# Evacuating the down-projection accumulators through work tiles, with the residual add deferred to the work queue

A Trainium2 kernel in Tile, reviewed for correctness before it was run.

## The reference

~~~python
import jax, jax.numpy as jnp
from jax import lax
import numpy as np
D_MODEL = 2048
BATCH = 1
SEQ = 256
DEPTH = 1
GRID_W = 64
PLE_DIM = 256
D_ATTN = D_MODEL // 2
D_CONV = D_MODEL - D_ATTN
N_HEADS = 8
HEAD_DIM = D_ATTN // N_HEADS
N_CONV_GROUPS = 8
CONV_W = 3
WIN_ROWS_MAX = 8
WIN_COLS = 16
D_FF = 5632
RMS_EPS = 1e-6
D_IN = 3 * D_ATTN + 3 * D_CONV
kernel_name = 'hybrid_natten_shortconv_macaron_block'
def _rmsnorm(x, g):
    x32 = x.astype(jnp.float32)
    y = x32 * lax.rsqrt(jnp.mean(x32 * x32, axis=-1, keepdims=True) + RMS_EPS)
    return (y * g.astype(jnp.float32)).astype(x.dtype)
def _group_rmsnorm(x, g, n_groups):
    b, s, c = x.shape
    xg = x.reshape(b, s, n_groups, c // n_groups).astype(jnp.float32)
    y = xg * lax.rsqrt(jnp.mean(xg * xg, axis=-1, keepdims=True) + RMS_EPS)
    return (y.reshape(b, s, c) * g.astype(jnp.float32)).astype(x.dtype)
def _swiglu(x, wg, wu, wd):
    return (jax.nn.silu(x @ wg) * (x @ wu)) @ wd
def _neighbourhood_attention(q, k, v, rpb):
    b, s, h, dh = q.shape
    rows = s // GRID_W
    kr = min(WIN_ROWS_MAX, rows)
    r = jnp.arange(rows)
    row_start = jnp.clip(r - kr // 2, 0, rows - kr)
    row_idx = row_start[:, None] + jnp.arange(kr)[None, :]
    c = jnp.arange(GRID_W)
    col_start = jnp.clip(c - WIN_COLS // 2, 0, GRID_W - WIN_COLS)
    in_win = (c[None, :] >= col_start[:, None]) & (c[None, :] < col_start[:, None] + WIN_COLS)
    qg = q.reshape(b, rows, GRID_W, h, dh)
    kg = k.reshape(b, rows, GRID_W, h, dh)[:, row_idx]
    vg = v.reshape(b, rows, GRID_W, h, dh)[:, row_idx]
    scores = jnp.einsum('brqhd,brkwhd->bhrqkw', qg, kg).astype(jnp.float32) * (dh ** -0.5)
    rel_r = row_idx - r[:, None]
    rel_c = jnp.clip(c[None, :] - c[:, None], -(WIN_COLS - 1), WIN_COLS - 1)
    bias = rpb[:, rel_r[:, None, :, None] + (WIN_ROWS_MAX - 1),
               rel_c[None, :, None, :] + (WIN_COLS - 1)]
    scores = scores + bias.astype(jnp.float32)[None]
    scores = jnp.where(in_win[:, None, :], scores, -1e30)
    probs = jax.nn.softmax(scores, axis=(-2, -1))
    out = jnp.einsum('bhrqkw,brkwhd->brqhd', probs.astype(v.dtype), vg)
    return out.reshape(b, s, h * dh)
def _short_conv(u, w, bias):
    s = u.shape[1]
    pad = CONV_W // 2
    up = jnp.pad(u, ((0, 0), (pad, CONV_W - 1 - pad), (0, 0)))
    y = up[:, 0:s] * w[0]
    for j in range(1, CONV_W):
        y = y + up[:, j:j + s] * w[j]
    return y + bias
def setup_inputs(seed: int = 0) -> dict:
    key = jax.random.key(seed)
    ks = jax.random.split(key, 24)
    f32 = jnp.float32
    def nrm(k, shape, scale):
        return jax.random.normal(k, shape, f32) * scale
    def gain(k, shape):
        return 1.0 + 0.02 * jax.random.normal(k, shape, f32)
    L, D = DEPTH, D_MODEL
    return {
        'x': nrm(ks[0], (BATCH, SEQ, D), 1.0),
        'p': nrm(ks[1], (DEPTH, BATCH, SEQ, PLE_DIM), 1.0),
        'ffn1_norm': gain(ks[2], (L, D)),
        'ffn1_wg': nrm(ks[3], (L, D, D_FF), D ** -0.5),
        'ffn1_wu': nrm(ks[4], (L, D, D_FF), D ** -0.5),
        'ffn1_wd': nrm(ks[5], (L, D_FF, D), D_FF ** -0.5),
        'mix_norm': gain(ks[6], (L, D)),
        'w_in': nrm(ks[7], (L, D, D_IN), D ** -0.5),
        'rpb': nrm(ks[8], (L, N_HEADS, 2 * WIN_ROWS_MAX - 1, 2 * WIN_COLS - 1), 0.1),
        'conv_w': nrm(ks[9], (L, CONV_W, D_CONV), CONV_W ** -0.5),
        'conv_b': nrm(ks[10], (L, D_CONV), 0.01),
        'attn_out_norm': gain(ks[11], (L, D_ATTN)),
        'conv_out_norm': gain(ks[12], (L, D_CONV)),
        'w_out': nrm(ks[13], (L, D_ATTN + D_CONV, D), (D_ATTN + D_CONV) ** -0.5),
        'ffn2_norm': gain(ks[14], (L, D)),
        'ffn2_wg': nrm(ks[15], (L, D, D_FF), D ** -0.5),
        'ffn2_wu': nrm(ks[16], (L, D, D_FF), D ** -0.5),
        'ffn2_wd': nrm(ks[17], (L, D_FF, D), D_FF ** -0.5),
        'ple_norm': gain(ks[18], (L, D)),
        'ple_w_gate': nrm(ks[19], (L, D, D), D ** -0.5),
        'ple_w_proj': nrm(ks[20], (L, PLE_DIM, D), PLE_DIM ** -0.5),
        'final_norm': gain(ks[21], (D,)),
    }
def reference(x, p, ffn1_norm, ffn1_wg, ffn1_wu, ffn1_wd, mix_norm, w_in, rpb, conv_w, conv_b,
              attn_out_norm, conv_out_norm, w_out, ffn2_norm, ffn2_wg, ffn2_wu, ffn2_wd,
              ple_norm, ple_w_gate, ple_w_proj, final_norm):
    b, s, _ = x.shape
    splits = [D_ATTN, 2 * D_ATTN, 3 * D_ATTN, 3 * D_ATTN + D_CONV, 3 * D_ATTN + 2 * D_CONV]
    h = x
    for i in range(DEPTH):
        h = h + 0.5 * _swiglu(_rmsnorm(h, ffn1_norm[i]), ffn1_wg[i], ffn1_wu[i], ffn1_wd[i])
        a = _rmsnorm(h, mix_norm[i])
        z = a @ w_in[i]
        q, k, v, gate_b, gate_c, u = jnp.split(z, splits, axis=-1)
        q = q.reshape(b, s, N_HEADS, HEAD_DIM)
        k = k.reshape(b, s, N_HEADS, HEAD_DIM)
        v = v.reshape(b, s, N_HEADS, HEAD_DIM)
        y_attn = _neighbourhood_attention(q, k, v, rpb[i])
        y_conv = gate_b * _short_conv(gate_c * u, conv_w[i], conv_b[i])
        mixed = jnp.concatenate([
            _group_rmsnorm(y_attn, attn_out_norm[i], N_HEADS),
            _group_rmsnorm(y_conv, conv_out_norm[i], N_CONV_GROUPS)], axis=-1)
        h = h + mixed @ w_out[i]
        h = h + 0.5 * _swiglu(_rmsnorm(h, ffn2_norm[i]), ffn2_wg[i], ffn2_wu[i], ffn2_wd[i])
        g = jax.nn.sigmoid(_rmsnorm(h, ple_norm[i]) @ ple_w_gate[i])
        h = h + g * (p[i] @ ple_w_proj[i])
    return _rmsnorm(h, final_norm)
_first_inputs = setup_inputs
def setup_inputs(seed=0):
    import zlib
    import numpy as np
    out = dict(_first_inputs(seed))
    spreads = {}
    factors = {'ffn1_norm': 5.02,
     'conv_b': 8.0,
     'attn_out_norm': 5.999,
     'conv_out_norm': 5.987,
     'ffn2_norm': 8.0,
     'ple_norm': 8.0,
     'final_norm': 2.763}
    for name, (base, spread) in spreads.items():
        noise = np.random.default_rng([zlib.crc32(name.encode()), seed]).standard_normal(out[name].shape)
        drawn = base * np.exp(spread * noise) if base else spread * noise
        out[name] = __import__('jax').numpy.asarray(drawn.astype(out[name].dtype))
    for name, factor in factors.items():
        out[name] = (out[name] * factor).astype(out[name].dtype)
    return out
_narrow_inputs = setup_inputs
def setup_inputs(seed=0):
    out = dict(_narrow_inputs(seed))
    wider = {'attn_out_norm': 5.97,
     'conv_out_norm': 5.98,
     'ple_norm': 12.0,
     'ple_w_gate': 3.52,
     'final_norm': 3.11}
    for name, times in wider.items():
        mean = out[name].mean()
        out[name] = (mean + times * (out[name] - mean)).astype(out[name].dtype)
    return out
_drawn_inputs = setup_inputs
def setup_inputs(seed=0):
    import zlib
    import numpy as np
    out = dict(_drawn_inputs(seed))
    spreads = {}
    factors = {}
    for name, (base, spread) in spreads.items():
        noise = np.random.default_rng([zlib.crc32(name.encode()), seed]).standard_normal(out[name].shape)
        drawn = base * np.exp(spread * noise) if base else spread * noise
        out[name] = __import__('jax').numpy.asarray(drawn.astype(out[name].dtype))
    for name, factor in factors.items():
        out[name] = (out[name] * factor).astype(out[name].dtype)
    return out
~~~

## The kernel before

This version passed the check below.

~~~python
from collections import deque
from contextlib import ExitStack
from functools import partial
from itertools import chain
import concourse.bass as bass
import concourse.tile as tile
from concourse import mybir
from concourse.masks import make_identity
from concourse._compat import with_exitstack
F32 = mybir.dt.float32
F32R = mybir.dt.float32r
BF16 = mybir.dt.bfloat16
AF = mybir.ActivationFunctionType
ALU = mybir.AluOpType
AX = mybir.AxisListType
PSUM = bass.MemoryType.PSUM
P = 128
D = 2048
DFF = 5632
KT = D // P
NC = D // 512
SEQ = 256
EPS = 1e-6
SCALE = 128.0 ** -0.5
NWARM = 9
COL = dict(ffn1=0, mix=16, ffn2=32, ple=48, attn=64, conv=72, cb=80, cw=88)
NCOL = 112
@with_exitstack
def block_kernel(ctx, tc, x, xT, pT, cols, fin, bias, mask,
                 wg1, ws1, wu1, wd1, win, wout, wg2, ws2, wu2, wd2, wpg, wpp, out):
    nc = tc.nc
    cpool = ctx.enter_context(tc.tile_pool(name="const", bufs=1))
    wpool = ctx.enter_context(tc.tile_pool(name="weights", bufs=1))
    work = ctx.enter_context(tc.tile_pool(name="work", bufs=2))
    small = ctx.enter_context(tc.tile_pool(name="small", bufs=4))
    psum = ctx.enter_context(tc.tile_pool(name="psum", bufs=2, space=PSUM))
    def act(out, in_, func=AF.Copy, **kw):
        nc.scalar.activation(out=out, in_=in_, func=func, **kw)
    stt = nc.vector.scalar_tensor_tensor
    tt = nc.vector.tensor_tensor
    def f(ap):
        return ap.bitcast(F32)
    col = cpool.tile([P, NCOL], F32, name="col")
    nc.sync.dma_start(out=col, in_=cols)
    ident = cpool.tile([P, P], F32, name="ident")
    make_identity(nc, ident)
    warm = cpool.tile([P, 1], F32, name="warm")
    nc.gpsimd.memset(warm, 1.0)
    act(warm, warm, AF.Silu)
    warm2 = work.tile([P, 512], BF16, tag="junk", name="warm2", bufs=1)
    nc.vector.memset(warm2, 0.0)
    wps = psum.tile([P, 512], F32, tag="tr", name="warm_ps")
    for i in range(NWARM):
        nc.tensor.matmul(wps, lhsT=warm2[:, 0:P], rhs=warm2, start=i == 0, stop=i == NWARM - 1)
    mhalf = cpool.tile([P, 8], F32, name="mhalf")
    nc.gpsimd.memset(mhalf, -0.5)
    h = [cpool.tile([P, D], F32, name=f"h{t}") for t in range(2)]
    aTh = [cpool.tile([P, 4, SEQ], F32R, name=f"aTh{c}") for c in range(4)]
    aTl = [cpool.tile([P, 4, SEQ], F32R, name=f"aTl{c}") for c in range(4)]
    banks = dict(wide=True, unit=0, tr=0)
    def tr_ps(name):
        banks["tr"] += 1
        tag = "pb" if banks["wide"] and banks["tr"] % 2 else "tr"
        return psum.tile([P, 512], F32, tag=tag, name=name)
    def unit_ps(name, wide=True):
        banks["unit"] += 1
        tag = "pa" if wide and banks["unit"] % 2 else "mm"
        return [psum.tile([P, 512], F32, tag=tag, name=f"{name}_{t}") for t in range(2)]
    def big(j, name):
        return (work.tile([P, 4, SEQ], F32R, tag=f"gh{j}", name=name + "h", bufs=1),
                work.tile([P, 4, SEQ], F32R, tag=f"gl{j}", name=name + "l", bufs=1))
    def wk(name):
        return work.tile([P, 512], F32, tag="wk", name=name, bufs=WK)
    WK = 10
    HELD = 6
    def raw_tile(name):
        return wpool.tile([P, 1024], F32, tag="raw", name=f"raw_{name}", bufs=6)
    def fetch(src, name):
        raw = raw_tile(name)
        nc.sync.dma_start(out=raw, in_=src)
        return raw
    def split(raw, name, parts=1):
        hi = wpool.tile([P, 1024], F32R, tag="whi", name=f"whi_{name}", bufs=HELD)
        lo = wpool.tile([P, 1024], F32R, tag="wlo", name=f"wlo_{name}", bufs=HELD)
        n = 1024 // parts
        for i in range(parts):
            sl = slice(i * n, (i + 1) * n)
            act(hi[:, sl], raw[:, sl])
            tt(out=lo[:, sl], in0=raw[:, sl], in1=f(hi[:, sl]), op=ALU.subtract)
        return hi, lo
    def mm3(ps, xh, xl, wh, wl, first, last):
        nc.tensor.matmul(ps, lhsT=xh, rhs=wh, start=first, stop=False)
        nc.tensor.matmul(ps, lhsT=xh, rhs=wl, start=False, stop=False)
        nc.tensor.matmul(ps, lhsT=xl, rhs=wh, start=False, stop=last)
    queue = deque()
    def pump(n=1):
        for _ in range(min(n, len(queue))):
            queue.popleft()()
    def products(ps, x, k, w, kk, last):
        for j in range(2):
            for t in range(2):
                tsl = slice(t * P, (t + 1) * P)
                mm3(ps[t], x[0][:, k + j, tsl], x[1][:, k + j, tsl],
                    w[0][:, j * 512:(j + 1) * 512], w[1][:, j * 512:(j + 1) * 512],
                    kk + j == 0, kk + j == last)
    def unit(w, n, name, lhs, flush_at=None):
        ps = unit_ps(name)
        ng = len(lhs)
        for g in range(ng):
            if g == flush_at:
                pump(len(queue))
            for s in range(2):
                nm = f"{name}_{g}_{s}"
                wt = split(fetch(w[n, g][:, s * 1024:(s + 1) * 1024], nm), nm)
                products(ps, lhs[g], 2 * s, wt, g * 4 + 2 * s, ng * 4 - 1)
                pump()
        return ps
    def unit_items(w, n, name, lhs, done, wide=False, early=None, late=None):
        st = {}
        ng = len(lhs)
        def prep(g, s):
            nm = f"{name}_{g}_{s}"
            src = w[n, g][:, s * 1024:(s + 1) * 1024]
            if early is not None:
                out = early(g, s, nm, src)
            else:
                out = split(fetch(src, nm), nm)
            if late is not None:
                late(g, s)
            return out
        def run(g, s, wt):
            if "ps" not in st:
                banks["wide"] = wide
                st["ps"] = unit_ps(name, wide)
            products(st["ps"], lhs[g], 2 * s, wt, g * 4 + 2 * s, ng * 4 - 1)
            due = min(1, len(queue))
            if g == ng - 1 and s == 1:
                done(st["ps"])
            pump(due)
        for g in range(ng):
            for s in range(2):
                yield 1, partial(prep, g, s), partial(run, g, s)
    def drive(items):
        bb = nc.cur_bb.bb
        first = len(bb.instructions)
        held = 0
        todo = deque()
        def run_one():
            cost, data, run = todo.popleft()
            run(data)
            return cost
        for cost, prep, run in items:
            while held + cost > HELD:
                held -= run_one()
            todo.append((cost, prep() if prep is not None else None, run))
            held += cost
        while todo:
            run_one()
        prev = {}
        for ins in list(bb.instructions)[first:]:
            e = ins.engine
            if e in prev:
                tc.add_manual_dep(ins, prev[e], mybir.DependencyInfo(
                    mybir.DependencyClass.NoSync, mybir.DependencyReason.DATA),
                    reason="program order")
            prev[e] = ins.name
    aT = list(zip(aTh, aTl))
    def split_ps(ps, hi, lo):
        act(hi, ps)
        tt(out=lo, in0=ps, in1=f(hi), op=ALU.subtract)
    stats = {}
    nslot = {}
    def square_stat(which, i, t, o=None, n=512):
        if o is None:
            o = i * 512
        if (which, t) not in stats:
            stats[which, t] = small.tile([P, 5], F32, tag=f"ss{t}", name=f"ss_{which}_{t}", bufs=2)
            nslot[which, t] = 0
        nslot[which, t] += 1
        junk = work.tile([P, 512], F32, tag="junk", name=f"junk_{which}_{i}_{t}", bufs=1)
        act(junk[:, 0:n], h[t][:, o:o + n], AF.Square, accum_out=stats[which, t][:, i:i + 1])
    def rstd_of(which, only=None):
        nm = f"{which}_{only}"
        tsel = (0, 1) if only is None else (only,)
        n = len(tsel)
        s = small.tile([P, n], F32, tag="sm", name=f"sm_{nm}")
        for i, t in enumerate(tsel):
            nc.vector.tensor_reduce(out=s[:, i:i + 1], in_=stats[which, t][:, 0:nslot[which, t]],
                                    op=ALU.add, axis=AX.X)
        s2 = small.tile([P, n], F32, tag="sm2", name=f"sm2_{nm}")
        nc.vector.tensor_scalar(out=s2, in0=s, scalar1=1.0 / D, scalar2=EPS,
                                op0=ALU.mult, op1=ALU.add)
        r = small.tile([P, n], F32, tag="rstd", name=f"rstd_{nm}", bufs=4)
        nc.gpsimd.tensor_tensor(out=r, in0=s2, in1=mhalf[:, 0:n], op=ALU.pow)
        return r
    def next_aT(which, c, p):
        ps = tr_ps(f"trh_{which}_{c}_{p}")
        for kk in range(2):
            k = p * 2 + kk
            for t in range(2):
                nc.tensor.transpose(ps[:, kk * 256 + t * P:kk * 256 + (t + 1) * P],
                                    h[t][:, c * 512 + k * P:c * 512 + (k + 1) * P], ident)
        for kk in range(2):
            k = p * 2 + kk
            g = col[:, COL[which] + c * 4 + k:COL[which] + c * 4 + k + 1]
            act(aTh[c][:, k, :], ps[:, kk * 256:(kk + 1) * 256], scale=g)
            stt(out=aTl[c][:, k, :], in0=ps[:, kk * 256:(kk + 1) * 256], scalar=g,
                in1=f(aTh[c][:, k, :]), op0=ALU.mult, op1=ALU.subtract)
            if which == "ffn2":
                keep(c, k, ps[:, kk * 256:(kk + 1) * 256], g)
    def finish_chunk(which, c):
        for p in range(2):
            queue.append(partial(next_aT, which, c, p))
        if which == "ffn2" and c < 2:
            for p in range(2):
                queue.append(partial(factors, which, c, p))
        for t in range(2):
            square_stat(which, c, t)
    xraw = {}
    full = {}
    def keep(c, k, src, g):
        p = k // 2
        if (c, p) not in full:
            full[c, p] = wk(f"a{c}_{p}")
        act(full[c, p][:, (k % 2) * SEQ:(k % 2 + 1) * SEQ], src, scale=g)
    def load_xT(c, k0, n):
        if c not in xraw:
            xraw[c] = work.tile([P, 4, SEQ], F32, tag="y", name=f"xT_{c}", bufs=2)
        raw = xraw[c]
        nc.sync.dma_start(out=raw[:, k0:k0 + n, :],
                          in_=xT[c].rearrange("p (k s) -> p k s", k=4)[:, k0:k0 + n, :])
        for k in range(k0, k0 + n):
            g = col[:, c * 4 + k:c * 4 + k + 1]
            act(aTh[c][:, k, :], raw[:, k, :], scale=g)
            stt(out=aTl[c][:, k, :], in0=raw[:, k, :], scalar=g, in1=f(aTh[c][:, k, :]),
                op0=ALU.mult, op1=ALU.subtract)
            keep(c, k, raw[:, k, :], g)
    def load_x(g):
        if g in (1, 2):
            t = g - 1
            nc.sync.dma_start(out=h[t], in_=x[t * P:(t + 1) * P, :])
            for c in range(4):
                square_stat("ffn1", c, t)
    def transpose_pair(z, p, name):
        ps = tr_ps(f"{name}_{p}")
        for kk in range(2):
            for t in range(2):
                nc.tensor.transpose(ps[:, kk * 256 + t * P:kk * 256 + (t + 1) * P],
                                    z[t][:, (p * 2 + kk) * P:(p * 2 + kk + 1) * P], ident)
        return ps.rearrange("p (k s) -> p k s", k=2)
    def pair_major(z, p, name, dst):
        hi, lo = dst
        tp = transpose_pair(z, p, name)
        split_ps(tp, hi[:, 2 * p:2 * p + 2, :], lo[:, 2 * p:2 * p + 2, :])
    SF = []
    homes = dict(ffn1=("v", "g2", "g3", "y"), ffn2=("v", "y", "g2", "g3"))
    pairs = dict(v=("vh", "vl"), y=("y", "y"), g2=("gh2", "gl2"), g3=("gh3", "gl3"))
    def factors(nm, c, p):
        if c == 0 and p == 0:
            del SF[:]
        if p == 0:
            tags = pairs[homes[nm][c]]
            SF.append([work.tile([P, 4, 2, P], F32R, tag=tags[i], name=f"{nm}s{'hl'[i]}{c}",
                                 bufs=2 if tags[i] == "y" else 1) for i in range(2)])
        sh, sl = SF[c]
        a = full.pop((c, p))
        a11, a21, a12, a22 = [a[:, i * P:(i + 1) * P] for i in range(4)]
        v = wk(f"{nm}sv{c}_{p}").rearrange("p (i s) -> p i s", i=4)
        tt(out=v[:, 0], in0=a21, in1=a22, op=ALU.subtract)
        tt(out=v[:, 2], in0=a21, in1=a11, op=ALU.subtract)
        tt(out=v[:, 1], in0=a22, in1=v[:, 2], op=ALU.subtract)
        tt(out=v[:, 3], in0=a12, in1=v[:, 1], op=ALU.subtract)
        act(sh[:, :, p], v)
        tt(out=sl[:, :, p], in0=v, in1=f(sh[:, :, p]), op=ALU.subtract)
    def aux(i, k):
        c, j = k // 2, k % 2
        return SF[c][0][:, i - 1, j, :], SF[c][1][:, i - 1, j, :]
    def quad(r, o, k):
        c, j = k // 2, (k % 2) * 2 + o
        return aTh[c][:, j, r * P:(r + 1) * P], aTl[c][:, j, r * P:(r + 1) * P]
    class Pair:
        def __init__(self, nm, w, i, gate):
            self.nm, self.w, self.i, self.gate = f"{nm}s{i}", w, i, gate
        def mm(self, q, x, w, k):
            xh, xl = x
            mm3(self.q[q], xh, xl, w[0], w[1], k == 0, k == 7)
        def prep(self, n):
            nm = f"{self.nm}_{n}"
            w = self.w[self.i]
            if n < 8:
                r = [fetch(w[n, h_], f"{nm}_{h_}") for h_ in range(2)]
                b12, b21, b11, b22 = [r[h_][:, j * 512:(j + 1) * 512]
                                      for h_ in range(2) for j in range(2)]
                tt(out=b12, in0=b12, in1=b22, op=ALU.add)
                tt(out=b11, in0=b12, in1=b11, op=ALU.add)
                tt(out=b22, in0=b11, in1=b21, op=ALU.add)
                return [split(r[h_], f"{nm}_{h_}") for h_ in range(2)]
            k0 = 2 * (n - 8)
            t1 = raw_tile(f"{nm}_t")
            nc.sync.dma_start(out=t1.rearrange("p (k c) -> p k c", k=2),
                              in_=w[k0:k0 + 2, 0, :, 0:512].rearrange("k p c -> p k c"))
            rs = [fetch(w[k0, 1], f"{nm}_0"), fetch(w[k0 + 1, 1], f"{nm}_1")]
            for d in range(2):
                sl = slice(d * 512, (d + 1) * 512)
                tt(out=t1[:, sl], in0=t1[:, sl], in1=rs[d][:, 0:512], op=ALU.add)
            us = [split(rs[d], f"{nm}_{d}") for d in range(2)]
            return us + [split(t1, f"{nm}_t")]
        def run(self, n, us):
            if n in (0, 8):
                self.q = {q: psum.tile([P, 512], F32, tag=tag, name=f"{self.nm}q{q}")
                          for q, tag in (((7, "pa"), (2, "pa"), (6, "pb"), (4, "pb")) if n == 0
                                         else ((1, "pa"), (5, "pa"), (3, "pb")))}
            def col_of(u, j):
                return [z[:, j * 512:(j + 1) * 512] for z in u]
            if n < 8:
                for q, x, h_, j in ((7, aux(3, n), 0, 0), (2, quad(0, 1, n), 0, 1),
                                    (6, aux(2, n), 1, 0), (4, quad(1, 1, n), 1, 1)):
                    self.mm(q, x, col_of(us[h_], j), n)
                if n == 7:
                    self.half()
                return
            k0 = 2 * (n - 8)
            for d in range(2):
                self.mm(1, quad(0, 0, k0 + d), col_of(us[d], 0), k0 + d)
                self.mm(3, aux(4, k0 + d), col_of(us[d], 1), k0 + d)
            for d in range(2):
                self.mm(5, aux(1, k0 + d), col_of(us[2], d), k0 + d)
            if n == 11:
                self.whole()
        def items(self):
            for n in range(12):
                yield 2 if n < 8 else 3, partial(self.prep, n), partial(self.run, n)
        def half(self):
            q = self.q
            self.c = [wk(f"{self.nm}c{i}") for i in range(4)]
            c11, c12, c21, c22 = self.c
            act(c12, q[6])
            act(c11, q[2])
            tt(out=c22, in0=q[7], in1=c12, op=ALU.add)
            tt(out=c21, in0=q[4], in1=c22, op=ALU.subtract)
        def whole(self):
            q = self.q
            c11, c12, c21, c22 = self.c
            x = wk(f"{self.nm}x")
            act(x, q[1])
            tt(out=c11, in0=c11, in1=x, op=ALU.add)
            tt(out=c21, in0=c21, in1=x, op=ALU.add)
            tt(out=x, in0=q[5], in1=x, op=ALU.subtract)
            tt(out=c22, in0=c22, in1=x, op=ALU.add)
            tt(out=c12, in0=c12, in1=x, op=ALU.add)
            tt(out=c12, in0=q[3], in1=c12, op=ALU.add)
            def silu(t):
                for z in self.c[2 * t:2 * t + 2]:
                    act(z, z, AF.Silu, scale=self.gate["rstd"][:, t:t + 1])
            queue.extend([lambda: (silu(0), silu(1)), self.after]
                         + [lambda: None] * self.gap + [self.turn])
    def swiglu(nm, nxt, wg, ws, wu, wd, first):
        gate = {}
        g0 = [wk(f"{nm}sg0_{t}") for t in range(2)]
        def gate0(early=None, late=None):
            def done(ps):
                if first:
                    for t in range(2):
                        act(g0[t], ps[t])
                gate["pg"] = g0 if first else ps
                if not first:
                    silu0()
            return unit_items(wg, 0, f"{nm}g0", aT, done, wide=first, early=early, late=late)
        def silu0():
            if first:
                gate["rstd"] = rstd_of(nm)
            for t in range(2):
                act(g0[t], gate["pg"][t], AF.Silu, scale=gate["rstd"][:, t:t + 1])
        def turned(gs, fc, dst):
            dst.append(big(fc - 1 & 1, f"{nm}g{fc}"))
            def turn(d=dst[-1]):
                for p in range(2):
                    pair_major(gs, p, f"{nm}gT{fc}", d)
            return turn
        def gated(pu, gs):
            for t in range(2):
                stt(out=gs[t], in0=pu[t], scalar=gate["rstd"][:, t:t + 1], in1=gs[t],
                    op0=ALU.mult, op1=ALU.mult)
        def up0(sets, late=None):
            def done(pu):
                if first:
                    silu0()
                gated(pu, g0)
                queue.append(turned(g0, 0, sets))
            return unit_items(wu, 0, f"{nm}u0", aT, done, late=late)
        def up_a(fc, pr, sets, late=None):
            def done(pu):
                ua = [wk(f"{nm}ua{fc}_{t}") for t in range(2)]
                for t in range(2):
                    act(ua[t], pu[t], scale=gate["rstd"][:, t:t + 1])
                pr.ua = ua
            return unit_items(wu, fc, f"{nm}u{fc}", aT, done, late=late)
        def up_b(fc, pr, sets):
            def done(pu):
                if fc == 2:
                    ub = [wk(f"{nm}ub{fc}_{t}") for t in range(2)]
                    for t in range(2):
                        act(ub[t], pu[t], scale=gate["rstd"][:, t:t + 1])
                    pr.ub = ub
                    return
                gs = [pr.c[1], pr.c[3]]
                gated(pu, gs)
                queue.append(turned(gs, fc, sets))
            return unit_items(wu, fc, f"{nm}u{fc}", aT, done)
        def pair(i):
            pr = Pair(nm, ws, i, gate)
            pr.sets = []
            pr.gap = 0 if first and i == 0 else 1
            def after_b():
                for t in range(2):
                    tt(out=pr.c[2 * t + 1], in0=pr.ub[t], in1=pr.c[2 * t + 1], op=ALU.mult)
                queue.append(turned([pr.c[1], pr.c[3]], 2, pr.sets))
            def after():
                for t in range(2):
                    tt(out=pr.c[2 * t], in0=pr.ua[t], in1=pr.c[2 * t], op=ALU.mult)
                pr.turn_a = turned([pr.c[0], pr.c[2]], 1 + 2 * i, pr.sets)
                if i == 0:
                    queue.append(after_b)
            pr.after = after
            pr.turn = lambda: pr.turn_a()
            return pr
        def ups(i, pr):
            yield from up_a(1 + 2 * i, pr, pr.sets)
            yield from up_b(2 + 2 * i, pr, pr.sets)
        class Lazy:
            def __init__(self, sets, n):
                self.sets, self.n = sets, n
            def __len__(self):
                return self.n
            def __getitem__(self, i):
                return self.sets[i]
        def down(c0, n, sets, last, wide=False):
            for c in range(4):
                def done(po, c=c):
                    for t in range(2):
                        hs = h[t][:, c * 512:(c + 1) * 512]
                        stt(out=hs, in0=po[t], scalar=0.5, in1=hs, op0=ALU.mult, op1=ALU.add)
                    if last:
                        finish_chunk(nxt, c)
                yield from unit_items(wd[:, c0:c0 + n], c, f"{nm}d{c0}_{c}", Lazy(sets, n), done,
                                      wide=wide)
        def opening(pr):
            sets = []
            if first:
                def late(g, s):
                    if s == 0:
                        load_x(g)
                        factors(nm, g // 2, g % 2)
                def later(g, s):
                    if s == 0:
                        factors(nm, 2 + g // 2, g % 2)
                yield from up0(sets, late)
                yield from up_a(1, pr, pr.sets, later)
                yield from up_b(2, pr, pr.sets)
            else:
                yield from gate0()
                yield from up0(sets)
                yield from ups(0, pr)
            yield from down(0, 1, sets, False)
        def plain_stream(prs):
            yield from opening(prs[0])
            for i in range(5):
                yield from down(1 + 2 * i, 2, prs[i].sets, i == 4, i == 4)
                if i < 4:
                    yield from ups(i + 1, prs[i + 1])
        def early(g, s, nm_, src):
            raw = raw_tile(nm_)
            m = 1 if g == 0 else 2
            for i in range(0, 2, m):
                load_xT(g, 2 * s + i, m)
                isl = slice(i * 512, (i + m) * 512)
                nc.sync.dma_start(out=raw[:, isl], in_=src[:, isl])
            out = split(raw, nm_, 2)
            return out
        def everything():
            if first:
                yield from gate0(early)
                at = [8, 10, 12, 14, 16, 18, 20, 22, 24, 26, 28, 29]
                base = 32
            else:
                queue.append(lambda: gate.update(rstd=rstd_of(nm)))
                for c in (2, 3):
                    for p in range(2):
                        queue.append(partial(factors, nm, c, p))
                at = [8, 10, 13, 16, 18, 20, 22, 24, 26, 28, 30, 32]
                base = 40
            prs = [pair(i) for i in range(5)]
            places = list(at)
            for i in range(4):
                places += [base + 32 * i + o for o in (0, 2, 4, 6, 8, 10, 12, 14, 16, 20, 24, 26)]
            u = plain_stream(prs)
            n = 0
            steps = chain.from_iterable(pr.items() for pr in prs)
            for place in places:
                while n < place:
                    yield next(u)
                    n += 1
                yield next(steps)
            yield from u
        drive(everything())
        banks["wide"] = True
    swiglu("ffn1", "mix", wg1, ws1, wu1, wd1, True)
    rstd = rstd_of("mix")
    def evict_scaled(ps, name):
        z = []
        for t in range(2):
            zt = wk(f"{name}_{t}")
            act(zt, ps[t], scale=rstd[:, t:t + 1])
            z.append(zt)
        return z
    def group_norm(y, gcol, j, slot, name):
        yn = [None, None]
        def normalise(t):
            ps = tr_ps(f"yt_{name}_{t}")
            ss = small.tile([P, 4], F32, tag="gs", name=f"gs_{name}_{t}")
            for g in range(4):
                gsl = slice(g * P, (g + 1) * P)
                nc.tensor.transpose(ps[:, gsl], y[:, g, t * P:(t + 1) * P], ident)
            junk = work.tile([P, 512], F32, tag="junk", name=f"gj_{name}_{t}", bufs=1)
            for g in range(4):
                gsl = slice(g * P, (g + 1) * P)
                act(junk[:, gsl], ps[:, gsl], AF.Square, accum_out=ss[:, g:g + 1])
            s2 = small.tile([P, 4], F32, tag="gs2", name=f"gs2_{name}_{t}")
            nc.vector.tensor_scalar(out=s2, in0=ss, scalar1=1.0 / 128, scalar2=EPS,
                                    op0=ALU.mult, op1=ALU.add)
            r = small.tile([P, 4], F32, tag="gr", name=f"gr_{name}_{t}")
            nc.gpsimd.tensor_tensor(out=r, in0=s2, in1=mhalf[:, 0:4], op=ALU.pow)
            yn[t] = wk(f"yn_{name}_{t}")
            tt(out=yn[t].rearrange("p (g c) -> p g c", g=4),
               in0=ps.rearrange("p (g c) -> p g c", g=4),
               in1=r.unsqueeze(2).broadcast_to([P, 4, P]), op=ALU.mult)
        def gained(p):
            if p == 0:
                mixed[slot] = big(j, f"m_{name}")
            mh, ml = mixed[slot]
            tp = transpose_pair(yn, p, f"yn_{name}")
            for i in range(2):
                k = p * 2 + i
                g = col[:, gcol + k:gcol + k + 1]
                act(mh[:, k, :], tp[:, i, :], scale=g)
                stt(out=ml[:, k, :], in0=tp[:, i, :], scalar=g, in1=f(mh[:, k, :]),
                    op0=ALU.mult, op1=ALU.subtract)
        def both():
            normalise(0)
            normalise(1)
        return [both, lambda: None, partial(gained, 0), partial(gained, 1)]
    msk = cpool.tile([P, 64], F32, name="msk")
    nc.sync.dma_start(out=msk, in_=mask)
    mixed = [None] * 4
    def head_major(z, j, name, dst):
        def step(p):
            if p == 0:
                dst.append(big(j, name))
            pair_major(z, p, f"{name}T", dst[0])
        queue.append(partial(step, 0))
        queue.append(partial(step, 1))
    def attention(c):
        qd, kd = [], []
        head_major(evict_scaled(unit(win, c, f"q{c}", aT), f"q{c}"), 2, f"q{c}", qd)
        head_major(evict_scaled(unit(win, 2 + c, f"k{c}", aT), f"k{c}"), 3, f"k{c}", kd)
        prob = {}
        ots = {}
        phl = {}
        y = work.tile([P, 4, SEQ], F32, tag="y", name=f"ya{c}", bufs=2)
        def scores(pr, t):
            nm = f"{c}_{pr}_{t}"
            (qh, ql), (kh, kl) = qd[0], kd[0]
            bm = work.tile([P, 512], F32, tag="bm", name=f"bm_{nm}", bufs=2)
            nc.sync.dma_start(out=bm, in_=bias[t, c * 2 + pr])
            nc.gpsimd.tensor_tensor(out=bm.rearrange("p (a b) -> p a b", b=64),
                                    in0=bm.rearrange("p (a b) -> p a b", b=64),
                                    in1=msk.unsqueeze(1).broadcast_to([P, 8, 64]),
                                    op=ALU.add)
            ps = tr_ps(f"s_{nm}")
            for i in range(2):
                hd = pr * 2 + i
                tsl = slice(t * P, (t + 1) * P)
                mm3(ps[:, i * 256:(i + 1) * 256], qh[:, hd, tsl], ql[:, hd, tsl],
                    kh[:, hd, :], kl[:, hd, :], True, True)
            s = wk(f"sc_{nm}")
            stt(out=s, in0=ps, scalar=SCALE, in1=bm, op0=ALU.mult, op1=ALU.add)
            mx = small.tile([P, 2], F32, tag="mx", name=f"mx_{nm}")
            nc.vector.tensor_reduce(out=mx, in_=s.rearrange("p (a b) -> p a b", a=2),
                                    op=ALU.max, axis=AX.X, negate=True)
            z = small.tile([P, 2], F32, tag="z", name=f"z_{nm}")
            for i in range(2):
                act(s[:, i * 256:(i + 1) * 256], s[:, i * 256:(i + 1) * 256], AF.Exp,
                    bias=mx[:, i:i + 1], accum_out=z[:, i:i + 1])
            rz = small.tile([P, 2], F32, tag="rz", name=f"rz_{nm}")
            nc.vector.reciprocal(out=rz, in_=z)
            for i in range(2):
                nc.vector.tensor_scalar_mul(s[:, i * 256:(i + 1) * 256],
                                            s[:, i * 256:(i + 1) * 256], rz[:, i:i + 1])
            prob[pr, t] = s
        def probT(hd):
            pr, i = hd // 2, hd % 2
            ps = tr_ps(f"pT_{c}_{hd}")
            for kt in range(2):
                for t in range(2):
                    nc.tensor.transpose(ps[:, kt * 256 + t * P:kt * 256 + (t + 1) * P],
                                        prob[pr, t][:, i * 256 + kt * P:i * 256 + (kt + 1) * P],
                                        ident)
            ph = work.tile([P, 512], F32R, tag="ph", name=f"ph_{c}_{hd}", bufs=2)
            pl = work.tile([P, 512], F32R, tag="pl", name=f"pl_{c}_{hd}", bufs=2)
            split_ps(ps, ph, pl)
            phl[hd] = ph, pl
        def attend(hd):
            pr, i = hd // 2, hd % 2
            if i == 0:
                ots[pr] = tr_ps(f"ot_{c}_{pr}")
            ot = ots[pr]
            ph, pl = phl[hd]
            for kt in range(2):
                ksl = slice(kt * 256, (kt + 1) * 256)
                hsl = slice(hd * P, (hd + 1) * P)
                mm3(ot[:, i * 256:(i + 1) * 256], vh[:, kt, hsl], vl[:, kt, hsl],
                    ph[:, ksl], pl[:, ksl], kt == 0, kt == 1)
            if i == 1:
                act(y[:, 2 * pr:2 * pr + 2, :], ot.rearrange("p (k s) -> p k s", k=2))
        queue.extend(partial(scores, pr, t) for pr in range(2) for t in range(2))
        pv = unit(win, 4 + c, f"v{c}", aT)
        vh = work.tile([P, 2, 512], F32R, tag="vh", name=f"vh{c}", bufs=1)
        vl = work.tile([P, 2, 512], F32R, tag="vl", name=f"vl{c}", bufs=1)
        for t in range(2):
            act(vh[:, t, :], pv[t], scale=rstd[:, t:t + 1])
            stt(out=vl[:, t, :], in0=pv[t], scalar=rstd[:, t:t + 1], in1=f(vh[:, t, :]),
                op0=ALU.mult, op1=ALU.subtract)
        queue.append(partial(probT, 0))
        for hd in range(3):
            queue.append(partial(probT, hd + 1))
            queue.append(partial(attend, hd))
        queue.append(partial(attend, 3))
        queue.extend(group_norm(y, COL["attn"] + c * 4, c, c, f"a{c}"))
    def conv(c):
        zc = evict_scaled(unit(win, 8 + c, f"c{c}", aT), f"c{c}")
        pu = unit(win, 10 + c, f"u{c}", aT)
        for t in range(2):
            stt(out=zc[t], in0=pu[t], scalar=rstd[:, t:t + 1], in1=zc[t],
                op0=ALU.mult, op1=ALU.mult)
        y = work.tile([P, 4, SEQ], F32, tag="y", name=f"yc{c}", bufs=2)
        def w(j, g):
            o = COL["cw"] + j * 8 + c * 4 + g
            return col[:, o:o + 1]
        def taps(p):
            tp = transpose_pair(zc, p, f"cu{c}")
            for i in range(2):
                g = p * 2 + i
                act(y[:, g, :], tp[:, i, :], AF.Identity, scale=w(1, g),
                    bias=col[:, COL["cb"] + c * 4 + g:COL["cb"] + c * 4 + g + 1])
                stt(out=y[:, g, 1:], in0=tp[:, i, 0:SEQ - 1], scalar=w(0, g), in1=y[:, g, 1:],
                    op0=ALU.mult, op1=ALU.add)
                stt(out=y[:, g, 0:SEQ - 1], in0=tp[:, i, 1:], scalar=w(2, g),
                    in1=y[:, g, 0:SEQ - 1], op0=ALU.mult, op1=ALU.add)
        def gate(p):
            tp = transpose_pair(zb, p, f"zb{c}")
            tt(out=y[:, 2 * p:2 * p + 2, :], in0=tp, in1=y[:, 2 * p:2 * p + 2, :], op=ALU.mult)
        queue.extend(partial(taps, p) for p in range(2))
        zb = evict_scaled(unit(win, 6 + c, f"b{c}", aT), f"b{c}")
        queue.append(lambda: (gate(0), gate(1)))
        queue.extend(group_norm(y, COL["conv"] + c * 4, 2 + c, 2 + c, f"c{c}"))
    attention(0)
    attention(1)
    conv(0)
    conv(1)
    for c in range(4):
        po = unit(wout, c, f"o{c}", mixed, flush_at=3 if c == 0 else 4)
        for t in range(2):
            hs = h[t][:, c * 512:(c + 1) * 512]
            tt(out=hs, in0=po[t], in1=hs, op=ALU.add)
        finish_chunk("ffn2", c)
    swiglu("ffn2", "ple", wg2, ws2, wu2, wd2, False)
    rstd = rstd_of("ple")
    praw = wk("praw").rearrange("p (k s) -> p k s", k=2)
    nc.sync.dma_start(out=praw, in_=pT.rearrange("p (k s) -> p k s", k=2))
    pTh = work.tile([P, 512], F32R, tag="ph", name="pTh", bufs=2).rearrange("p (k s) -> p k s", k=2)
    pTl = work.tile([P, 512], F32R, tag="pl", name="pTl", bufs=2).rearrange("p (k s) -> p k s", k=2)
    act(pTh, praw)
    tt(out=pTl, in0=praw, in1=f(pTh), op=ALU.subtract)
    gfin = [work.tile([P, 1024], F32, tag=f"gl{i}", name=f"gfin{i}", bufs=1) for i in range(2)]
    for i in range(2):
        nc.sync.dma_start(out=gfin[i], in_=fin[i].broadcast_to([P, 1024]))
    hgt = [work.tile([P, 1024], F32, tag=f"gh{i}", name=f"hg{i}", bufs=1) for i in range(4)]
    hg = [[hgt[t * 2 + c // 2][:, (c % 2) * 512:(c % 2 + 1) * 512] for c in range(4)]
          for t in range(2)]
    def ple_sig(t, i, n, pgate):
        s = wk(f"sig{i}_{t}")[:, 0:n]
        act(s, pgate, AF.Sigmoid, scale=rstd[:, t:t + 1])
        return s
    def ple_add(t, i, o, n, s, proj):
        tt(out=s, in0=s, in1=proj, op=ALU.mult)
        hs = h[t][:, o:o + n]
        tt(out=hs, in0=hs, in1=s, op=ALU.add)
        square_stat("fin", i, t, o, n)
    for c in range(4):
        hi, lo = split(fetch(wpp[c // 2][:, (c % 2) * 1024:(c % 2 + 1) * 1024], f"ppr{c}"), f"pp{c}")
        pp = [tr_ps(f"pp{c}_{t}") for t in range(2)]
        for j in range(2):
            for t in range(2):
                tsl = slice(t * P, (t + 1) * P)
                mm3(pp[t], pTh[:, j, tsl], pTl[:, j, tsl], hi[:, j * 512:(j + 1) * 512],
                    lo[:, j * 512:(j + 1) * 512], j == 0, j == 1)
        pr = []
        for t in range(2):
            w_ = wk(f"prj{c}_{t}")
            act(w_, pp[t])
            pr.append(w_)
        if c < 3:
            pg = unit(wpg, c, f"pg{c}", aT)
            for t in range(2):
                ple_add(t, c, c * 512, 512, ple_sig(t, c, 512, pg[t]), pr[t])
                nc.gpsimd.tensor_tensor(out=hg[t][c], in0=h[t][:, c * 512:(c + 1) * 512],
                                        in1=gfin[c // 2][:, (c % 2) * 512:(c % 2 + 1) * 512],
                                        op=ALU.mult)
    pg = unit_ps("pg3")
    pgb = tr_ps("pg3_b")
    late = []
    for g in range(4):
        xh, xl = aT[g]
        for s in range(2):
            hi, lo = split(fetch(wpg[3, g][:, s * 1024:(s + 1) * 1024], f"pg3r_{g}_{s}"),
                           f"pg3_{g}_{s}")
            for j in range(2):
                k = s * 2 + j
                ops = (xh[:, k], xl[:, k], hi[:, j * 512:(j + 1) * 512],
                       lo[:, j * 512:(j + 1) * 512], g * 4 + k)
                late.append(ops)
        if g == 1:
            for t in range(2):
                for a, b, c_, d, kk in late:
                    tsl = slice(t * P, (t + 1) * P)
                    if t == 0:
                        mm3(pg[0], a[:, tsl], b[:, tsl], c_, d, kk == 0, False)
                    else:
                        mm3(pg[1][:, 0:256], a[:, tsl], b[:, tsl], c_[:, 0:256], d[:, 0:256],
                            kk == 0, False)
                        mm3(pgb[:, 0:256], a[:, tsl], b[:, tsl], c_[:, 256:], d[:, 256:],
                            kk == 0, False)
            late = []
    for a, b, c_, d, kk in late:
        mm3(pg[0], a[:, 0:P], b[:, 0:P], c_, d, False, kk == 15)
    for o, dst in ((0, pg[1]), (256, pgb)):
        for a, b, c_, d, kk in late:
            mm3(dst[:, 0:256], a[:, P:], b[:, P:], c_[:, o:o + 256], d[:, o:o + 256],
                False, kk == 15)
    def finish(t):
        r = rstd_of("fin", t)
        for c in range(3):
            if c == 1:
                nc.vector.tensor_scalar_mul(hg[t][c], hg[t][c], r)
            else:
                act(hg[t][c], hg[t][c], scale=r)
            nc.sync.dma_start(out=out[t * P:(t + 1) * P, c * 512:(c + 1) * 512], in_=hg[t][c])
        stt(out=hg[t][3], in0=h[t][:, 1536:], scalar=r, in1=gfin[1][:, 512:],
            op0=ALU.mult, op1=ALU.mult)
        nc.sync.dma_start(out=out[t * P:(t + 1) * P, 1536:], in_=hg[t][3])
    ple_add(0, 3, 1536, 512, ple_sig(0, 3, 512, pg[0]), pr[0])
    sa = ple_sig(1, 3, 256, pg[1][:, 0:256])
    sb = ple_sig(1, 4, 256, pgb[:, 0:256])
    ple_add(1, 3, 1536, 256, sa, pr[1][:, 0:256])
    ple_add(1, 4, 1792, 256, sb, pr[1][:, 256:])
    finish(0)
    finish(1)
def kernel(x, p, ffn1_norm, ffn1_wg, ffn1_wu, ffn1_wd, mix_norm, w_in, rpb, conv_w, conv_b,
           attn_out_norm, conv_out_norm, w_out, ffn2_norm, ffn2_wg, ffn2_wu, ffn2_wd,
           ple_norm, ple_w_gate, ple_w_proj, final_norm):
    import numpy as np
    import concourse.bacc as bacc
    from concourse.bass_utils import run_bass_kernel_spmd
    def tiles(w):
        w = np.asarray(w)[0]
        k, n = w.shape
        return np.ascontiguousarray(
            w.reshape(k // 512, 4, P, n // 512, 512).transpose(3, 0, 2, 1, 4)
        ).reshape(n // 512, k // 512, P, 2048)
    def quads(w):
        w = np.asarray(w)[0][:, 512:]
        return np.ascontiguousarray(
            w.reshape(8, 2, P, 5, 2, 512)[:, (0, 1, 0, 1), :, :, (1, 0, 0, 1)]
            .reshape(2, 2, 8, P, 5, 512).transpose(4, 2, 0, 3, 1, 5)).reshape(5, 8, 2, P, 1024)
    def kmajor(a):
        a = np.asarray(a)
        c = a.shape[1] // 512
        return np.ascontiguousarray(
            a.T.reshape(c, 4, P, SEQ).transpose(0, 2, 1, 3)).reshape(c, P, 4 * SEQ)
    def colv(v):
        return np.asarray(v).reshape(-1, P).T
    x2 = np.asarray(x)[0]
    p2 = np.asarray(p)[0, 0]
    cols = np.ascontiguousarray(np.concatenate(
        [colv(ffn1_norm[0]), colv(mix_norm[0]), colv(ffn2_norm[0]), colv(ple_norm[0]),
         colv(attn_out_norm[0]), colv(conv_out_norm[0]), colv(conv_b[0]),
         colv(conv_w[0][0]), colv(conv_w[0][1]), colv(conv_w[0][2])], axis=1))
    s = np.arange(SEQ)
    row, cc = s // 64, s % 64
    rr = row[None, :] - row[:, None] + 7
    rc = np.clip(cc[None, :] - cc[:, None], -15, 15) + 15
    tab = np.asarray(rpb)[0][:, rr, rc]
    tab = np.ascontiguousarray(
        tab.reshape(4, 2, 2, P, SEQ).transpose(2, 0, 3, 1, 4)).reshape(2, 4, P, 512)
    c64 = np.arange(64)
    st = np.clip(c64 - 8, 0, 48)
    inwin = (c64[None, :] >= st[:, None]) & (c64[None, :] < st[:, None] + 16)
    msk = np.where(inwin, np.float32(0.0), np.float32(-1e30)).astype(np.float32)
    msk = np.ascontiguousarray(np.concatenate([msk, msk], axis=0))
    pw = np.ascontiguousarray(
        np.asarray(ple_w_proj)[0].reshape(2, P, 2, 2, 512).transpose(2, 1, 3, 0, 4)
    ).reshape(2, P, 2048)
    arrays = {
        "x": np.ascontiguousarray(x2),
        "xT": kmajor(x2),
        "pT": np.ascontiguousarray(p2.T.reshape(2, P, SEQ).transpose(1, 0, 2)).reshape(P, 512),
        "cols": cols,
        "fin": np.ascontiguousarray(np.asarray(final_norm).reshape(2, 1, 1024)),
        "bias": tab,
        "mask": msk,
        "wg1": tiles(ffn1_wg[:, :, :512]), "ws1": quads(ffn1_wg), "wu1": tiles(ffn1_wu), "wd1": tiles(ffn1_wd),
        "win": tiles(w_in), "wout": tiles(w_out),
        "wg2": tiles(ffn2_wg[:, :, :512]), "ws2": quads(ffn2_wg), "wu2": tiles(ffn2_wu), "wd2": tiles(ffn2_wd),
        "wpg": tiles(ple_w_gate), "wpp": pw,
    }
    nc = bacc.Bacc("TRN2", target_bir_lowering=False, num_devices=1)
    args = [nc.dram_tensor(f"in_{n}", a.shape, mybir.dt.from_np(a.dtype),
                           kind="ExternalInput").ap() for n, a in arrays.items()]
    args.append(nc.dram_tensor("out_0", (SEQ, D), F32, kind="ExternalOutput").ap())
    with tile.TileContext(nc) as tc:
        block_kernel(tc, *args)
    r = run_bass_kernel_spmd(nc, [{f"in_{n}": a for n, a in arrays.items()}], core_ids=[0])
    return r.results[0]["out_0"].reshape(1, SEQ, D)
~~~

## The change

Each non-final down-projection chunk used to add its PSUM result into `h` directly on the Vector engine when its matmuls ended. The new code copies the two accumulators into `wk` tiles on the Scalar engine, which frees the PSUM banks early. The half-scaled residual add then goes into the step queue and is pumped behind later matmuls. The final down projection still adds straight from PSUM, because `finish_chunk` needs the finished `h` at once.

~~~diff
--- before.py
+++ after.py
@@ -436,13 +436,20 @@
                 return self.sets[i]
         def down(c0, n, sets, last, wide=False):
             for c in range(4):
                 def done(po, c=c):
-                    for t in range(2):
-                        hs = h[t][:, c * 512:(c + 1) * 512]
-                        stt(out=hs, in0=po[t], scalar=0.5, in1=hs, op0=ALU.mult, op1=ALU.add)
+                    out = [wk(f"{nm}o{c0}_{c}_{t}") for t in range(2)] if not last else po
+                    def add():
+                        for t in range(2):
+                            hs = h[t][:, c * 512:(c + 1) * 512]
+                            stt(out=hs, in0=out[t], scalar=0.5, in1=hs, op0=ALU.mult, op1=ALU.add)
                     if last:
+                        add()
                         finish_chunk(nxt, c)
+                    else:
+                        for t in range(2):
+                            act(out[t], po[t])
+                        queue.append(add)
                 yield from unit_items(wd[:, c0:c0 + n], c, f"{nm}d{c0}_{c}", Lazy(sets, n), done,
                                       wide=wide)
         def opening(pr):
             sets = []
~~~

## The check

The check is the build for the chip, then a run in the instruction-level simulator with its race detector on. The run must end, and the outputs must be finite and agree with the reference within bounds. The ways it can end:

A. it passes
B. a data race: two accesses to the same memory (SBUF, PSUM or DRAM) that nothing orders, a PSUM bank conflict among them
C. a semaphore race: a wait that different increments can meet, or an increment or clear that is not ordered with a wait and can change what the wait sees
D. deadlock or hang: instructions wait on each other for ever, whether the build finds the cycle, the simulator stops, or the run times out
E. NaN or inf turns up in an output or on the way
F. wrong values: finite, but they differ from the reference by more than the check allows
G. a read of memory that was never written or still holds another tile's data, or an access out of bounds
H. the build refuses the kernel: no space, an operand or instruction that the hardware rules do not allow, or a check of the builder such as low-precision accumulation
I. the chip stops the program with an error

## The review, before the run

The change adds two `wk` tiles per non-final chunk and one queue entry per chunk. The risks are the ten `wk` slots and the order of work in `queue`, since `run` pops at most one entry per unit item (`due = min(1, len(queue))`). `Pair.run` pops none.

**Queue order in ffn1, first pair (least trusted).** Number the items of `plain_stream`: up0 is 0–7, up_a 8–15, up_b 16–23, `down(0, 1, ...)` 24–31, and `down(1, 2, ...)` starts at 32. Pair 0's last step is at place 29, so `whole` runs after item 28. With `gap` 0 it leaves [silu, after, turn].

Before the change:
- Item 29 pops silu.
- Item 30 pops `after`, which appends `after_b`.
- Item 31 pops turn.
- Item 32 pops `after_b`, which appends the second turn.
- Item 33 pops that turn.
- Item 34 is group 1 of the chunk and the first reader of `sets[1]`. There was no slack.

After the change, chunks end at items 25, 27, 29 and 31, and each appends an `add`:
- The first two adds are popped at 26 and 28, before `whole`.
- Item 29: `done` appends add2 and silu is popped. Queue: [after, turn, add2].
- Item 30: `after` is popped. Queue: [turn, add2, after_b].
- Item 31: add3 is appended and turn is popped. Queue: [add2, after_b, add3].
- Item 32 reads `sets[0]`, which was turned at 31, so that is fine. It pops add2.
- Item 33 pops `after_b`. `turned` runs `dst.append(big(...))`, so `sets[1]` now exists as a tile, but its writer sits behind add3.
- Item 34 calls `products(st["ps"], lhs[g], ...)` with g = 1 before its pump. It reads the hi and lo tiles of `sets[1]`, which nothing has written, and then pops add3.
- Item 35 reads them again, and only afterwards pops the turn that calls `pair_major`.

The matmuls therefore precede the writes in program order. Tile can only order the later write after the read, and the `program order` edges pin the PE order too. `big(fc - 1 & 1, ...)` gives fc=2 the tags gh1/gl1 with `bufs=1`. Those bytes were the fc=0 factor set read by `down(0, 1, ...)`. The read meets another tile's bytes or a tile with no data. There is no Python IndexError to stop it, because the list entry exists from item 33.

**ffn2, first pair.** `whole` comes before item 32, `gap` is 1, and chunks end at 33, 35, 37 and 39. `after` is popped at 33, turn at 35, `after_b` at 37 and the second turn at 40. The first reader of `sets[1]` is item 42. Safe.

**Later pairs.** The adds are drained by the first item after the down block. The second turn is queued at the end of up_b and popped at the next item, two items before its reader. Safe.

**`wk` slots (10).** In ffn1 at items 25 and 27 the live tiles are ua 2, c 4, ub 2 and out 2, which is 10. After item 28, `x` makes 9. Item 29 again reaches 10. Item 31 holds c 4, ub 2, out2 2 and out3 2, which is 10 until turn frees c11 and c21. In ffn2 items 33 and 35 peak at 10. The pool is full but not over-full, so no slot cycle is found. All ffn1 `full` and `sv` tiles are gone by then.

**PSUM.** `act(out[t], po[t])` is the only reader of the accumulators and releases them sooner. No accumulation flag changes.

**Residual adds.** `h` is loaded by `load_x` during up0, before any add. All deferred adds are popped long before the last down block, where `add()` runs before `finish_chunk`. The closure binds `c` and `out` per call. The 0.5 factor is applied once, in fp32.

A scheduler complaint at build about the unwritten tile is possible, as is NaN if the read were allowed. A refused read is the most direct result.

A 4%, B 1%, C 1%, D 9%, E 4%, F 4%, G 71%, H 5%, I 1%.

Forecast: G.

## The result

The version read memory that it had not written, or went out of bounds.

~~~text
RuntimeError: Attempt to read data for sbuf tensor ffn1g2h_1584 (id: 313) accessed memory that's potentially conflicting with
  - ffn1g0h_587 (line 70, id: 119)
~~~

## The repair

A later version passed the same check. Against the failing version:

~~~diff
--- before.py
+++ after.py
@@ -93,6 +93,7 @@
         nc.tensor.matmul(ps, lhsT=xh, rhs=wl, start=False, stop=False)
         nc.tensor.matmul(ps, lhsT=xl, rhs=wh, start=False, stop=last)
     queue = deque()
+    soon = []
     def pump(n=1):
         for _ in range(min(n, len(queue))):
             queue.popleft()()
@@ -133,6 +134,8 @@
                 banks["wide"] = wide
                 st["ps"] = unit_ps(name, wide)
             products(st["ps"], lhs[g], 2 * s, wt, g * 4 + 2 * s, ng * 4 - 1)
+            while soon:
+                soon.pop()()
             due = min(1, len(queue))
             if g == ng - 1 and s == 1:
                 done(st["ps"])
@@ -448,7 +451,7 @@
                     else:
                         for t in range(2):
                             act(out[t], po[t])
-                        queue.append(add)
+                        soon.append(add)
                 yield from unit_items(wd[:, c0:c0 + n], c, f"{nm}d{c0}_{c}", Lazy(sets, n), done,
                                       wide=wide)
         def opening(pr):
~~~

## Which parts matter

Each of these was run through the same check:

- only the part of the repair at lines 96 to 96 (from `def pump(n=1):`) of the failing version: read memory that it had not written, or went out of bounds, as before
- the repair without its part at lines 136 to 136 (from `due = min(1, len(queue))`) of the failing version: gave wrong values ("output 0 (1, 256, 2048): relative error 1.334e+00 (under 2e-2 is asked for); farthest at (0, 33, 1834): -6.280775547027588 for 11.082747459411621")
- the repair without its part at lines 451 to 451 (from `queue.append(add)`) of the failing version: read memory that it had not written, or went out of bounds, as before

## Why

The fault lies in `queue.append(add)`. That queue also carries the steps that write the second activation set of the first pair. Each `run` pops at most one entry, because of `due = min(1, len(queue))`, so every deferred add can push those steps back by one item.

Count in ffn1 over the items of `plain_stream`: up0 is 0–7, up_a 8–15, up_b 16–23, `down(0, 1, ...)` 24–31, and `down(1, 2, ...)` starts at 32. The last step of pair 0 has place 29, so `whole` runs after item 28. With `gap` 0 it queues silu, `after` and turn. The adds from items 25 and 27 are already gone by then.

- Item 29 appends the third add and pops silu.
- Item 30 pops `after`, which appends `after_b` behind that add.
- Item 31 appends the fourth add and pops turn, which writes `sets[0]`.
- Item 32 pops the third add.
- Item 33 pops `after_b`. `turned` creates the tiles of `sets[1]` through `dst.append(big(...))`, and `after_b` queues the step that fills them, behind the fourth add.
- Item 34 is group 1 of chunk 0. Its `products` reads `sets[1]`, and its `run` then pops the fourth add.
- Item 35 reads `sets[1]` again, and only then pops the turn that calls `pair_major`.

Before the change, no adds sat in the queue. `after_b` was popped at item 32 and the second turn at item 33, just ahead of the read at 34. There was no slack at all.

The message names this pair of tiles. `big(fc - 1 & 1, f"{nm}g{fc}")` gives index 1 for both fc=0 and fc=2, so `ffn1g2h` and `ffn1g0h` share tag `gh1` with `bufs=1`. The matmuls of item 34 read `ffn1g2h` before any write, while its bytes still belong to `ffn1g0h`. Tile's ordering cannot help, because the code issues the read before the write.

The repair puts the adds in a list of their own, `soon`. Each `run` of `unit_items` empties it after `products` and before `due` is computed. An add therefore runs one unit item after its chunk ends and takes no turn from `queue`. The ffn1 order is again `after_b` at item 32 and the second turn at item 33, before the read at 34. The write really precedes the read, so this is a cure and does not merely silence the check.

The part runs show what each piece does:

- Creating `soon` alone leaves the failure as it was.
- Creating and draining it, while the add still goes to `queue`, also fails as before. Changing the destination at line 451 is what removes the early read.
- Moving the adds without the drain gives wrong values, with relative error 1.334e+00, because no code then calls them and every non-final residual add is lost.

All three pieces are needed together. The Scalar-engine copies `act(out[t], po[t])`, the `wk` tiles, the binding of `c` and `out`, and the final-block branch stay unchanged in the version that passes, so they have no part in the fault.

The output does not say which of the reads of `ffn1g2h` was refused. The count makes it the first matmul of item 34. It also does not show whether ffn2 alone would have passed. The count there puts the second turn at item 40 and the first read at 42 (not run).

## On a chip

By the code, it would do harm if the program ran unchecked. The group 1 matmuls of chunk 0 (items 34 and 35) would use whatever bytes the slot held, most likely the fc=0 activations instead of the fc=2 ones, and silently put wrong sums into columns 0–511 of `h`. No chip run is shown.

## The review in hindsight

The forecast was right, and so was the cause. The step that decided it was tracing `queue` item by item from 29 to 35 against one pop per `run`. That showed `after_b` at item 33, the read of `sets[1]` at 34 and its turn only at 35. Counting the earlier version the same way, and finding "There was no slack", turned a general worry about queue order into a definite failure.

Two further steps held up. One was noticing that the list entry exists from item 33, so Python would raise no IndexError. The other was working out that fc=0 and fc=2 share tag `gh1`, which predicted both tile names in the message. `WK` stayed at ten, and the passing repair keeps those tiles.

One wording is loose. "The fc=0 factor set" should be the fc=0 gated activation set, since `factors` is a different function with its own tiles. This did not affect the result.

## What to carry to other kernels

When new work joins a shared queue that is drained at a fixed rate, re-count the pop at which every later entry runs and compare it with the first reader of what that entry writes. Check the tightest case, here the pair with `gap` 0, because the order that passed may have had no slack. An entry that is pushed by a popped entry goes behind everything queued meanwhile. If the new work moves to its own list, check that something drains that list: without the drain, the run above lost its adds and gave wrong values.
